# A change to a kernel

A Trainium2 kernel in Tile. Each change is traced through the code before it is run; then its result is given, and at the end why.

## The inputs

From the reference program:

~~~python
D_MODEL = 1024
BATCH = 1
SEQ = 256
DEPTH = 2
GRID_W = 64
CTX_LEN = 256
HEAD_DIM = 64
ROPE_BASE = 10000.0
RMS_EPS = 1e-6
GLA_HEADS = 4
GLA_DK = 32
GLA_DV = 64
GLA_LR = 16
GLA_NORMALIZER = 16.0
GLA_CHUNK = 64
DIFF_HEADS = 4
DIFF_HD = 64
DIFF_QB = 128
NA_HEADS = 4
NA_HD = 64
WIN_R = 8
WIN_C = 16
GLA_QK = GLA_HEADS * GLA_DK
GLA_V = GLA_HEADS * GLA_DV
DIFF_QK = DIFF_HEADS * 2 * DIFF_HD
DIFF_V = DIFF_HEADS * 2 * DIFF_HD
NA_W = NA_HEADS * NA_HD
MIX_WIDTH = GLA_V + DIFF_V + NA_W
IN_NAMES = ('gq', 'gk', 'gv', 'gg', 'gdf', 'gdb', 'dq', 'dk', 'dv', 'nq', 'nk', 'nv')
IN_SIZES = (GLA_QK, GLA_QK, GLA_V, GLA_V, GLA_LR, GLA_LR, DIFF_QK, DIFF_QK, DIFF_V, NA_W, NA_W, NA_W)
IN_COLS = sum(IN_SIZES)
FFN_DENSE = 2816
N_EXPERTS = 8
TOP_K = 2
FFN_EXPERT = 3584
N_DENSE = (DEPTH + 1) // 2
N_MOE = DEPTH // 2
kernel_name = 'hymba_gla_diff_natten_moe_prefix_dit'
_drawn_inputs = setup_inputs
def setup_inputs(seed: int = 0) -> dict:
    key = jax.random.key(seed)
    ks = jax.random.split(key, 24)
    f32 = jnp.float32
    nrm = lambda k, shape, s: jax.random.normal(k, shape, f32) * s
    D = D_MODEL
    return {
        'x': nrm(ks[0], (BATCH, SEQ, D), 1.0),
        'c': nrm(ks[1], (BATCH, D), 1.0),
        'ctx': nrm(ks[2], (BATCH, CTX_LEN, D), 1.0),
        'c_ctx': nrm(ks[3], (D,), 1.0),
        'w_mod': nrm(ks[4], (DEPTH, D, 6 * D), 0.5 * D ** -0.5),
        'b_mod': nrm(ks[5], (DEPTH, 6 * D), 0.01),
        'g_norm1': 1.0 + nrm(ks[6], (DEPTH, D), 0.1),
        'g_norm2': 1.0 + nrm(ks[7], (DEPTH, D), 0.1),
        'w_in': nrm(ks[8], (DEPTH, D, IN_COLS), D ** -0.5),
        'gla_w_dec_up': nrm(ks[9], (DEPTH, 2, GLA_LR, GLA_QK), GLA_LR ** -0.5),
        'gla_b_dec': nrm(ks[10], (DEPTH, 2, GLA_QK), 0.1),
        'gla_g_norm': 1.0 + nrm(ks[11], (DEPTH, GLA_DV), 0.1),
        'diff_lambda': nrm(ks[12], (DEPTH, 4, DIFF_HD), 0.1),
        'diff_g_norm': 1.0 + nrm(ks[13], (DEPTH, 2 * DIFF_HD), 0.1),
        'na_rpb': nrm(ks[14], (DEPTH, NA_HEADS, 2 * WIN_R - 1, 2 * WIN_C - 1), 0.1),
        'w_out': nrm(ks[15], (DEPTH, MIX_WIDTH, D), MIX_WIDTH ** -0.5),
        'w_ffn_gate': nrm(ks[16], (N_DENSE, D, FFN_DENSE), D ** -0.5),
        'w_ffn_up': nrm(ks[17], (N_DENSE, D, FFN_DENSE), D ** -0.5),
        'w_ffn_down': nrm(ks[18], (N_DENSE, FFN_DENSE, D), FFN_DENSE ** -0.5),
        'w_router': nrm(ks[19], (N_MOE, D, N_EXPERTS), D ** -0.5),
        'w_moe_gate': nrm(ks[20], (N_MOE, N_EXPERTS, D, FFN_EXPERT), D ** -0.5),
        'w_moe_up': nrm(ks[21], (N_MOE, N_EXPERTS, D, FFN_EXPERT), D ** -0.5),
        'w_moe_down': nrm(ks[22], (N_MOE, N_EXPERTS, FFN_EXPERT, D), FFN_EXPERT ** -0.5),
        'g_final': 1.0 + nrm(ks[23], (D,), 0.1),
    }
def setup_inputs(seed=0):
    import zlib
    import numpy as np
    out = dict(_drawn_inputs(seed))
    spreads = {}
    factors = {'b_mod': 3.014,
     'gla_b_dec': 6.884,
     'gla_g_norm': 3.104,
     'diff_lambda': 4.234,
     'na_rpb': 33.234}
    for name, (base, spread) in spreads.items():
        noise = np.random.default_rng([zlib.crc32(name.encode()), seed]).standard_normal(out[name].shape)
        drawn = base * np.exp(spread * noise) if base else spread * noise
        out[name] = __import__('jax').numpy.asarray(drawn.astype(out[name].dtype))
    for name, factor in factors.items():
        out[name] = (out[name] * factor).astype(out[name].dtype)
    return out
~~~

## The kernel

This version passes the check below. Parts that the changes do not touch are left out, as marked.

~~~python
import math
from contextlib import ExitStack
import numpy as np
import concourse.bass as bass
import concourse.tile as tile
from concourse import mybir
from concourse.bass import ds, ts
from concourse.masks import make_identity
from concourse._compat import with_exitstack
F32 = mybir.dt.float32
F32R = mybir.dt.float32r
U32 = mybir.dt.uint32
I32 = mybir.dt.int32
AF = mybir.ActivationFunctionType
ALU = mybir.AluOpType
AX = mybir.AxisListType
PSUM = bass.MemoryType.PSUM
P = 128
D = 1024
KD = 8
NL = 256
NT = 512
FD = 2816
FE = 3584
NE = 8
EPS = 1e-6
PRI = 1
FILLS = "21011010111002110010110011100|11|11100021101|00|2101101110212121110|2".split("|")
PF = (1, 3)
NBIG = 4
FB = 896
FK = FB // 128
CAPS = [P] * NBIG + [P // 2] * (NE - NBIG)
LN_EXP = "natural_log_exp_and_others"
C_GQ, C_GV, C_GD, C_DQ, C_DK, C_DV, C_NQ, C_NK, C_NV = 0, 256, 768, 800, 1312, 1824, 2336, 2592, 2848
TAB = {}
TAB_N = 0
# ... lines 38 to 41 left out
TAB_C = TAB["triu"][0]
TAB_D = TAB["scF"][0] - TAB_C
def host_consts():
    t = np.zeros((P, TAB_N), np.float32)
    def put(name, v):
        o, n = TAB[name]
        t[:, o:o + n] = np.asarray(v, np.float32).reshape(-1, n)
# ... lines 49 to 75 left out
    same = (p[:, None] // 64) == (p[None, :] // 64)
# ... lines 77 to 84 left out
):
# ... lines 86 to 91 left out
    def f32(ap):
        return ap.bitcast(F32)
    const = ctx.enter_context(tc.tile_pool(name="const", bufs=1))
    ident = const.tile([P, P], F32, name="ident")
    make_identity(nc, ident)
    ones = const.tile([P, P], F32, name="ones")
    nc.vector.memset(ones, 1.0)
    eps_t = const.tile([P, 1], F32, name="eps_t")
    nc.vector.memset(eps_t, EPS)
    res = ctx.enter_context(tc.tile_pool(name="res", bufs=1))
    xT = res.tile([P, KD, NT], F32, name="xT")
    vT = const.tile([P, 2, P], F32, name="vT")
    modT = [const.tile([P, 48, 2], F32, name=f"modT{l}") for l in range(2)]
    Sz = const.tile([P, KD, 32], F32, name="Sz")
    nc.gpsimd.memset(Sz, 0.0)
    big = ExitStack()
    wk = big.enter_context(tc.tile_pool(name="wk", bufs=2))
    hp = big.enter_context(tc.tile_pool(name="hp", bufs=1))
    wp = big.enter_context(tc.tile_pool(name="wp", bufs=2))
    pmm = big.enter_context(tc.tile_pool(name="pmm", bufs=2, space=PSUM))
    ptp = big.enter_context(tc.tile_pool(name="ptp", bufs=2, space=PSUM))
    psc = big.enter_context(tc.tile_pool(name="psc", bufs=4, space=PSUM))
    def tmp(name):
        return wk.tile([P, 512], F32, tag="t", name=name, bufs=8)
    def bank(pool, name):
        return pool.tile([P, 512], F32, tag="b", name=name)
    def load_w(dram, kk, n):
        w32 = wp.tile([P, 2048], F32, tag="w32", name="w32", bufs=3)
        wh = wp.tile([P, 2048], F32R, tag="wh", name="wh", bufs=2)
        wl = wp.tile([P, 2048], F32R, tag="wl", name="wl", bufs=2)
        m = kk * n
        with tc.high_priority(offset=PRI):
            nc.sync.dma_start(w32[:, :m].rearrange("p (k n) -> p k n", n=n), dram)
            act(wh[:, :m], w32[:, :m], AF.Copy)
            tt(wl[:, :m], w32[:, :m], f32(wh[:, :m]), ALU.subtract)
        return (wh[:, :m].rearrange("p (k n) -> p k n", n=n),
                wl[:, :m].rearrange("p (k n) -> p k n", n=n))
    def mm3(ps, stat, mov, first, last):
        (sh, sl), (mh, ml) = stat, mov
        mm(ps, lhsT=sh, rhs=mh, start=first, stop=False)
        mm(ps, lhsT=sh, rhs=ml, start=False, stop=False)
        mm(ps, lhsT=sl, rhs=mh, start=False, stop=last)
    nc.scalar.preload_act_table_set(LN_EXP)
    vrow = tmp("vrow")[:, 0:256].rearrange("p (j n) -> p j n", n=P)
    nc.vector.memset(vrow, 0.0)
    rows = lambda ap: ap.rearrange("(k p) -> k p", p=P)
    rows2 = lambda ap: ap.rearrange("l (k p) -> (l k) p", p=P)
    nc.sync.dma_start(vrow[0:8, 0, :], rows(c[0]))
    nc.scalar.dma_start(vrow[8:16, 0, :], rows(c_ctx))
# ... lines 141 to 149 left out
    sp = sps.enter_context(tc.tile_pool(name="sp", bufs=14))
    xld = []
    for t in range(4):
        xld.append(sp.tile([P, D], F32, tag="ld", name="xld"))
        nc.sync.dma_start(xld[t], (x if t < 2 else ctxt)[0, (t % 2) * P:(t % 2) * P + P, :])
    ssq0 = const.tile([P, 4], F32, name="ssq0")
    for t in range(4):
        jk = wp.tile([P, 1024], F32, tag="wmod", name="sqj", bufs=3)
# ... lines 158 to 176 left out
    sc_e = const.tile([P, 16], F32, name="sc_e")
# ... lines 178 to 182 left out
    def mod_finish(l, c0, ps, n):
        row = tmp("mrow")
        act(row[:, :n], ps[:, :n], AF.Copy)
        pt = bank(ptp, "ptmod")
        nq = n // P
        for q in range(nq):
            nc.tensor.transpose(pt[:, q * P:(q + 1) * P], row[:, q * P:(q + 1) * P], ident)
        mt = modT[l][:, c0 // P:c0 // P + nq, :]
        nc.vector.reduce_sum(mt, pt[:, :n].rearrange("p (q g s) -> p q s g", g=4, s=32)[:, :, 0:2, :], axis=AX.X)
        tt(mt, mt, bmT[l][:, c0 // P:c0 // P + nq].unsqueeze(2).to_broadcast([P, nq, 2]), ALU.add)
    def mod_cols(l, c0, n, pool=None):
        ps = bank(psc, "psmod")
        for k0 in (0, 4):
            if pool:
                w32 = pool.tile([P, D], F32, tag="ld", name="wmod0")
            else:
                w32 = wp.tile([P, 1024], F32, tag="wmod", name="wmod", bufs=3)
# ... lines 200 to 206 left out
    Amod = const.tile([P, 2, 2, KD, 2], F32, name="Amod")
    def make_A(l, n, ks=(0, 2, 4, 6)):
        g = (g1T if n == 0 else g2T)[l]
        o = 8 if n == 0 else 32
        for k in ks:
            a = Amod[:, l, n, k:k + 2]
            nc.vector.tensor_scalar_add(a, modT[l][:, o + k:o + k + 2, :], 1.0)
            tt(a, a, g[:, k:k + 2].unsqueeze(2).to_broadcast([P, 2, 2]), ALU.mult)
    def sumsq(acc, k, W):
        sq = tmp("sq")
        dst = acc[0] if k == 0 else sq
        act(dst[:, :W], xT[:, k, :W], AF.Square)
        if k == KD - 1:
            acc.append(sq)
        elif k:
            tt(acc[0][:, :W], acc[0][:, :W], sq[:, :W], ALU.add)
    def norm_rstd(acc, W):
        ps = bank(psc, "psn")
        for i in range(2):
            mm(ps[:, :W], lhsT=ones, rhs=acc[i][:, :W], start=i == 0, stop=i == 1)
        r = tmp("rstd")
        act(r[:, :W], ps[:, :W], AF.Ln, bias=eps_t, scale=1.0 / D)
        act(r[:, :W], r[:, :W], AF.Exp, scale=-0.5)
        return r
    def h_tiles():
        return (hp.tile([P, KD, NT], F32R, tag="hH", name="hH"),
                hp.tile([P, KD, NT], F32R, tag="hL", name="hL"))
    def norm_mod(l, n, r, W, h, ks=range(KD)):
        hH, hL = h
        o = 0 if n == 0 else 24
        for k in ks:
            t = tmp("nt")
            for s in range(W // NL):
                cs = slice(s * NL, s * NL + NL)
                sh = modT[l][:, o + k, s:s + 1]
                stt(t[:, cs], xT[:, k, cs], Amod[:, l, n, k, s:s + 1], r[:, cs], op0=ALU.mult, op1=ALU.mult)
                act(hH[:, k, cs], t[:, cs], AF.Identity, bias=sh)
                stt(hL[:, k, cs], t[:, cs], sh, f32(hH[:, k, cs]), op0=ALU.add, op1=ALU.subtract)
    def tb(name, src=None, base=0):
        o, n = TAB[name]
        return (src if src is not None else tab)[:, o - base:o - base + n]
    flip = [0]
    def copy_bal(dst, src, scale=None):
        flip[0] ^= 1
        if flip[0]:
            act(dst, src, AF.Copy, scale=1.0 if scale is None else scale)
        elif scale is None:
            nc.vector.tensor_copy(dst, src)
        else:
            nc.vector.tensor_scalar_mul(dst, src, scale)
    def win(l, c0, n):
        return w_in[l, :, c0:c0 + n].rearrange("(k p) n -> p k n", p=P)
    class FirstProj:
        def __init__(self, l, W):
            self.l, self.W = l, W
        def load(self):
            g32 = tmp("g32")[:, :256]
            g = wk.tile([P, 512], F32R, tag="t", name="gdw", bufs=8)
            nc.sync.dma_start(g32.rearrange("p (k n) -> p k n", n=32), win(self.l, C_GD, 32))
            gv = g.rearrange("p (k s n) -> p k s n", s=2, n=32)
            g3 = g32.rearrange("p (k n) -> p k n", n=32)
            act(gv[:, :, 0], g3, AF.Copy)
            tt(gv[:, :, 1], g3, f32(gv[:, :, 0]), ALU.subtract)
            self.ws = [g.rearrange("p (k n) -> p k n", n=64), load_w(win(self.l, C_GQ, 256), KD, 256)]
            self.ps = [bank(psc, "psp"), bank(pmm, "psp"), bank(pmm, "psp")]
        def load_v(self):
            self.wv = load_w(win(self.l, C_GV, 256), KD, 256)
        def run(self, h, ks):
            for k in ks:
                for j in range(2):
                    mm(self.ps[0][:64, :], lhsT=self.ws[0][:, k, :], rhs=h[j][:, k, :], start=k == 0 and j == 0, stop=k == KD - 1 and j == 1)
                for i, wc in ((1, self.W), (2, NT)):
                    m0, w = (i - 1) * P, self.ws[1]
                    mm3(self.ps[i][:, :wc], (w[0][:, k, m0:m0 + P], w[1][:, k, m0:m0 + P]),
                        (h[0][:, k, :wc], h[1][:, k, :wc]), k == 0, k == KD - 1)
        def out(self, dsts):
            for i, (d, n) in enumerate(zip(dsts, (64, P, P))):
                copy_bal(d[:n], self.ps[i][:n, :d.shape[1]])
# ... lines 285 to 303 left out
    def proj_tok(l, h, c0, ncols, tiles, dst, w0=None):
        hH, hL = h
        for b0 in range(0, ncols, 256):
            w = w0 or load_w(win(l, c0 + b0, 256), KD, 256)
            for t in tiles:
                ps = bank(pmm, "psq")
                for k in range(KD):
                    mm3(ps[:, :256], (hH[:, k, t * P:(t + 1) * P], hL[:, k, t * P:(t + 1) * P]),
                        (w[0][:, k, :], w[1][:, k, :]), k == 0, k == KD - 1)
                copy_bal(dst[:, t, b0:b0 + 256], ps[:, :256])
    def gla(l, h, fp, gqk, gv, gg, qdt, kit, stl, fill):
        full = l == 0
        QW = NT if full else NL
# ... lines 317 to 343 left out
        for d in range(2):
# ... lines 345 to 361 left out
            dec = wk.tile([P, 8], F32, tag="gdec", name="gdec")
# ... lines 363 to 384 left out
            S = None
            st = {}
            us = {}
            for tp in ((2, 0) if d == 0 else (2, 0)):
# ... lines 389 to 399 left out
                for n in order:
# ... lines 401 to 411 left out
                    S = Sn
# ... lines 413 to 416 left out
        for t in qt:
            parts = []
            for d in range(2):
# ... lines 420 to 424 left out
                am = (wk.tile([P, 512], F32, tag="att", name="gat", bufs=4) if d == 0 else tmp("gatb")).rearrange("p (h n) -> p h n", n=P)
# ... lines 426 to 432 left out
        for t in qt:
# ... lines 434 to 448 left out
            ss = wk.tile([P, 4], F32, tag="gss", name="gss")
# ... lines 450 to 458 left out
    def gla_mix(l, gg, mixH, mixL):
        for t in range(4 if l == 0 else 2):
            pt = bank(ptp, "pto")
            for j in range(2):
                nc.tensor.transpose(pt[:, j * P:(j + 1) * P], gg[:, t, j * P:(j + 1) * P], ident)
            pv = pt[:, :256].rearrange("p (j n) -> p j n", n=P)
            cs = slice(t * P, (t + 1) * P)
            act(mixH[:, 0:2, cs], pv, AF.Copy, scale=ggT[l])
            stt(mixL[:, 0:2, cs], pv, ggT[l], f32(mixH[:, 0:2, cs]), op0=ALU.mult, op1=ALU.subtract)
    def softmax_rows(ps, W, nsum, pe, col):
        mx = wk.tile([P, 1], F32, tag="mx", name="mx", bufs=6)
        nc.vector.tensor_reduce(mx, ps[:, :W], axis=AX.X, op=ALU.max, negate=True)
        act(pe[:, :W], ps[:, :W], AF.Exp, bias=mx, accum_out=nsum[:, col:col + 1])
    def transpose_keys(dst, qi, src, nk):
        pt = bank(ptp, "ptp")
        for kc in range(nk):
            nc.tensor.transpose(pt[:, kc * P:(kc + 1) * P], src[:, kc * P:(kc + 1) * P], ident)
        for j in range(0, nk, 2):
            copy_bal(dst[j // 2][:, :, qi * P:(qi + 1) * P],
                     pt[:, j * P:(j + 2) * P].rearrange("p (k n) -> p k n", n=P))
    def scores(name, q, k, W, q0, k0):
        ps = [bank(psc, name) for _ in range(2)]
        for m in range(2):
            r = slice(64 * m, 64 * m + 64)
            mm(ps[m][:, :W], lhsT=q[r, q0:q0 + P], rhs=k[r, k0:k0 + W], start=True, stop=True)
        return ps
    def rope(z, h0):
        pr = bank(psc, "psr")
        for j in range(2):
            mm(pr[:, j * NL:(j + 1) * NL], lhsT=tb("rot"), rhs=z[:, h0 + j, :NL], start=True, stop=True)
        t1 = tmp("rt1").rearrange("p (j n) -> p j n", n=NL)
        t2 = tmp("rt2").rearrange("p (j n) -> p j n", n=NL)
        tt(t1, z[:, h0:h0 + 2, :NL], tb("cos").unsqueeze(1).to_broadcast([P, 2, NL]), ALU.mult)
        tt(t2, pr.rearrange("p (j n) -> p j n", n=NL), tb("sin").unsqueeze(1).to_broadcast([P, 2, NL]), ALU.mult)
        tt(z[:, h0:h0 + 2, :NL], t1, t2, ALU.add)
    def diff(l, dq, dk, dv, heads, fill):
        for h in heads:
            for s in range(2 if l == 0 else 1):
                k0 = 0 if s == 0 else NL
                W = NT - k0
                nk = W // P
                aT = [wk.tile([P, 512], F32, tag="att", name="aT", bufs=4).rearrange("p (k n) -> p k n", n=NL)
                      for _ in range(nk // 2)]
                for qi in range(2):
                    pe = []
                    sm = wk.tile([P, 2], F32, tag="sm", name="sm", bufs=4)
# ... lines 505 to 527 left out
    def na_bias_load(l):
        nb = zp.tile([P, 2, 4, 4, 64], F32, tag="z5", name="nbias")
        base = rpb[l]
        for qi in range(2):
            for rr in range(2):
                for h in range(4):
                    src = bass.AP(base.tensor, base.offset + h * 465 + (4 + 2 * qi + rr) * 31 - 48,
                                  [[1, 64], [31, 4], [1, 64]])
                    nc.gpsimd.dma_start(nb[64 * rr:64 * rr + 64, qi, h], src)
        return nb
    def na_bias_mask(nb):
        nmask = tmp("nmask")
        nc.scalar.dma_start(nmask, k_tab[:, TAB["namask"][0]:TAB["namask"][0] + 512])
        bias = []
        for qi in range(2):
            bv = nb[:, qi].rearrange("p h r c -> p h (r c)")
            stt(bv, bv, 1.0, nmask[:, qi * NL:(qi + 1) * NL].unsqueeze(1).to_broadcast([P, 4, NL]),
                op0=ALU.mult, op1=ALU.add)
            bias.append(bv)
        return bias
    def na(l, nq, nk_, nv, bias, fill):
        began = False
        for s in range(2 if l == 0 else 1):
            k0 = 0 if s == 0 else NL
            W = NT - k0
            nk = W // P
            for hp_ in range(2):
                aTs = [[wk.tile([P, 512], F32, tag="att", name="nT", bufs=4).rearrange("p (k n) -> p k n", n=NL)
                        for _ in range(nk // 2)] for _ in range(2)]
                for qi in range(2):
                    ps2 = scores("psn_", nq[:, hp_], nk_[:, hp_], W, s * NL + qi * P, k0)
                    for hh in range(2):
# ... lines 560 to 562 left out
                        sm = wk.tile([P, 2], F32, tag="sm", name="smn", bufs=4)
# ... lines 564 to 579 left out
    def residual(ps, l, g0, m, W):
        for s in range(W // NL):
            cs = slice(s * NL, s * NL + NL)
            stt(xT[:, m, cs], ps[:, cs], modT[l][:, g0 + m, s:s + 1], xT[:, m, cs], op0=ALU.mult, op1=ALU.add)
    def mixer(l, h, fp, fill):
        nonlocal zp
        W = NT if l == 0 else NL
        zs = ExitStack()
        zr = ExitStack()
        zp = zs.enter_context(tc.tile_pool(name="zp", bufs=1, reuse_waits="tile"))
        zq = zr.enter_context(tc.tile_pool(name="zq", bufs=1, side="right", reuse_waits="tile"))
        gqk = zp.tile([P, W + NT], F32, tag="z0", name="gqk")
        gv = zp.tile([P, 4, 256], F32, tag="z1", name="gv")
        gg = zp.tile([P, W // P, 256], F32, tag="z2", name="gg")
        dq = zp.tile([P, 4, W], F32, tag="dq", name="dq")
        qdt = zp.tile([P, 2, W], F32, tag="z3", name="qdt")
        st0 = zp.tile([P, 7, 256], F32, tag="z5", name="st0")
        dk = zq.tile([P, 4, NT], F32, tag="dk", name="dk")
        dv = zq.tile([P, 4, NT], F32, tag="dv", name="dv")
        kit = zq.tile([P, 2, W], F32, tag="z4", name="kit")
        st1 = zq.tile([P, 7 if l == 0 else 6, 256], F32, tag="z6", name="st1")
# ... lines 601 to 617 left out
        nq = zp.tile([P, 2, W], F32, tag="z0", name="nq")
        nk_ = zp.tile([P, 2, NT], F32, tag="z3", name="nk")
        nv = zp.tile([P, 4, 256], F32, tag="z1", name="nv")
# ... lines 621 to 628 left out
        mH = hp.tile([P, KD, NT], F32R, tag="hH", name="mH")
        mL = hp.tile([P, KD, NT], F32R, tag="hL", name="mL")
        def split(ks):
            for k in ks:
                sv = dq[:, k - 2, :W] if k < 6 else nq[:, k - 6, :W]
                act(mH[:, k, :W], sv, AF.Copy)
                tt(mL[:, k, :W], sv, f32(mH[:, k, :W]), ALU.subtract)
# ... lines 636 to 643 left out
        for m2 in range(4):
            w = load_w(w_out[l, :, m2 * 256:m2 * 256 + 256].rearrange("(k p) n -> p k n", p=P), KD, 256)
            for mi in range(2):
# ... lines 647 to 652 left out
                sumsq(acc, m, W)
            if l == 1 and m2 in PF:
                prefetch(PF.index(m2))
        return acc
    def ffn(h, fill):
        hH, hL = h
        fs = ExitStack()
        fp = fs.enter_context(tc.tile_pool(name="fp", bufs=12))
        acc = None
        for f0, f1 in ((0, 12), (12, 22)):
            gs = []
            for fb in range(f0, f1, 2):
                wg = load_w(wf_g[0, :, fb * P:(fb + 2) * P].rearrange("(k p) n -> p k n", p=P), KD, 256)
                wu = load_w(wf_u[0, :, fb * P:(fb + 2) * P].rearrange("(k p) n -> p k n", p=P), KD, 256)
                for fi in range(2):
# ... lines 668 to 676 left out
                    gh = fp.tile([P, NT], F32R, tag="gh", name="gh")
                    gl = fp.tile([P, NT], F32R, tag="gl", name="gl")
# ... lines 679 to 696 left out
    def filler(todo, plan):
        plan = list(plan)
        def fill():
            for _ in range(int(plan.pop(0)) if plan else 0):
                if todo:
                    todo.pop(0)()
        return fill
    def pool(name, bufs=1, **kw):
        return ctx.enter_context(tc.tile_pool(name=name, bufs=bufs, reuse_waits="tile", **kw))
    mr32 = mpr = None
    ready = {}
    n_load = [0]
    wr = tab2 = None
    def open_ring():
        nonlocal mr32, wr, tab2
        mr32 = pool("mr32", 1, side="right")
        wr = mr32.tile([P, KD, 32], F32, name="wr")
        nc.gpsimd.memset(wr, 0.0)
        nc.gpsimd.dma_start(wr[:, :, 0:NE], w_router[0].rearrange("(k p) e -> p k e", p=P))
        tab2 = mr32.tile([P, TAB_D], F32, name="tab2")
        nc.gpsimd.dma_start(tab2, k_tab[:, TAB_C:TAB_C + TAB_D])
    def ring_tile(nm):
        return mr32.tile([P, 2048], F32, tag=nm, name="e32")
    def convert(i, w32, dram, kk, n, pl):
        wh = pl.tile([P, 2048], F32R, tag="wh", name="eh")
        wl = pl.tile([P, 2048], F32R, tag="wl", name="el")
# ... lines 723 to 727 left out
                nc.sync.dma_start(wv[:, :, hh], dv[:, :, hh])
        else:
            nc.sync.dma_start(w32.rearrange("p (k n) -> p k n", n=n), dram)
        st = 4 if i < 8 else (2 if i in (NE * 42 - 2, NE * 42 - 1) else 8)
        h3 = wh.rearrange("p (b n) -> p b n", n=256)
        l3 = wl.rearrange("p (b n) -> p b n", n=256)
        for a in range(0, 8, st):
            b = slice(a, a + st)
            act(h3[:, b], w[:, b], AF.Copy)
            tt(l3[:, b], w[:, b], f32(h3[:, b]), ALU.subtract)
        return wh, wl
    def prefetch(i):
        nonlocal mpr
        if i == 0:
            mpr = pool("mpr", 2, side="right")
        ready[i] = convert(i, ring_tile(f"r{i}"), wm_g[0, 0, i * 512:(i + 1) * 512, 0:512].rearrange("(k p) n -> p k n", p=P), 4, 512, mpr)
    zp = None
    pr = bank(psc, "psr")
    for t in range(4):
        mm(pr[:, t * P:(t + 1) * P], lhsT=ssq0[:, t:t + 1].to_broadcast([P, P]), rhs=ident, start=True, stop=True)
    r = tmp("rstd")
    act(r, pr, AF.Copy)
    h = h_tiles()
    fp = FirstProj(0, NT)
    def start_mods(k0):
        mod_cols(0, P * k0, 256, sp)
        mod_cols(0, D + P * k0, 256, sp)
    start_mods(0)
    fp.load()
    for k0 in (0, 2, 4, 6):
        make_A(0, 0, (k0,))
        norm_mod(0, 0, r, NT, h, range(k0, k0 + 2))
        if k0 < 6:
            start_mods(k0 + 2)
        else:
            fp.load_v()
        fp.run(h, range(k0, k0 + 2))
    lamb = tmp("lamb").rearrange("p (l f d) -> p l f d", l=2, f=4)
    nc.gpsimd.dma_start(lamb, lam_in.rearrange("(o l) f d -> o l f d", o=1).to_broadcast([P, 2, 4, 64]))
    lamc = const.tile([P, 2], F32, name="lamc")
    lprod = tmp("lprod")[:, 0:256].rearrange("p (f d) -> p f d", d=64)
    lv = lamb.rearrange("p l (a b) d -> p (l a) b d", b=2)
    tt(lprod, lv[:, :, 0, :], lv[:, :, 1, :], ALU.mult)
    lsum = const.tile([P, 4], F32, name="lsum")
    nc.vector.reduce_sum(lsum, lprod, axis=AX.X)
    act(lsum, lsum, AF.Exp)
    for l in range(2):
        li = 0.8 - 0.6 * math.exp(-0.3 * l)
        tt(lamc[:, l:l + 1], lsum[:, 2 * l + 1:2 * l + 2], lsum[:, 2 * l:2 * l + 1], ALU.subtract)
        nc.vector.tensor_scalar_add(lamc[:, l:l + 1], lamc[:, l:l + 1], -li)
    gdl = const.tile([P, 2], F32, name="gdl")
    for l in range(2):
        nc.vector.tensor_scalar_mul(gdl[:, l:l + 1], gdT[l], 1.0 - (0.8 - 0.6 * math.exp(-0.3 * l)))
    sps.close()
    tabp = big.enter_context(tc.tile_pool(name="tabp", bufs=1))
    tab = tabp.tile([P, TAB_C], F32, name="tab")
    nc.sync.dma_start(tab, k_tab[:, 0:TAB_C])
    mskF = tabp.tile([P, 2, P], U32, name="mskF")
    nc.sync.dma_start(mskF, k_mask)
    todo = [lambda j=j: mod_cols(0, 256 * j, 256) for j in range(8, 24)]
    todo += [lambda j=j: mod_cols(1, 256 * j, 256) for j in range(24)]
    acc = mixer(0, h, fp, filler(todo, FILLS[0]))
    make_A(0, 1)
    fill = filler(todo, FILLS[1])
    fill()
    r = norm_rstd(acc, NT)
    fill()
    h = h_tiles()
    norm_mod(0, 1, r, NT, h)
    acc = ffn(h, filler(todo, FILLS[2]))
    tc.keep_in_program_order(nc.scalar.preload_act_table_set(LN_EXP))
    make_A(1, 0)
    fill = filler(todo, FILLS[3])
    fill()
    r = norm_rstd(acc, NT)
    fill()
    h = h_tiles()
    norm_mod(1, 0, r, NT, h)
    fp = FirstProj(1, NL)
    fp.load()
    fp.load_v()
    fp.run(h, range(KD))
    acc = mixer(1, h, fp, filler(todo, FILLS[4]))
    fill = filler(todo, FILLS[5])
    make_A(1, 1)
    r = norm_rstd(acc, NL)
    fill()
    assert not todo
    for k in range(KD):
        t = tmp("nt2")[:, :NL]
        stt(t, xT[:, k, :NL], Amod[:, 1, 1, k, 0:1], r[:, :NL], op0=ALU.mult, op1=ALU.mult)
        act(xT[:, k, NL:NT], t, AF.Identity, bias=modT[1][:, 24 + k, 0:1])
    big.close()
    mp = pool("mp")
    mpc = pool("mpc")
    mp2 = pool("mp2")
    mpw = pool("mpw")
    mp3 = pool("mp3")
    pgu = pool("pgu", 1, space=PSUM)
    pdn = pool("pdn", 1, space=PSUM)
    pmt = pool("pmt", 2, space=PSUM)
    slots = {"w": lambda: mpw.tile([P, 2048], F32, tag="w32", name="e32"),
             "c": lambda: mpc.tile([P, 2048], F32, tag="w32", name="e32"),
             "xh": lambda: mp.tile([P, 2048], F32, tag="xeH0", name="e32"),
             "xl": lambda: mp.tile([P, 2048], F32, tag="xeL0", name="e32"),
             "xt": lambda: mp2.tile([P, 2048], F32, tag="xtk", name="e32"),
             "y": lambda: mp2.tile([P, 2048], F32, tag="y", name="e32"),
             "xc": lambda: xT[:, :, NL:NT]}
    first = ["r0", "r1", "r2", "w", "c", "r0", "r1", "xh", "xl", "xt", "y", "r2", "xc"]
    ring = ["w", "c", "r0", "r1", "xh", "xl", "xt", "y", "r2", "xc"]
    until = {"xc": 36, "xt": 42, "y": 42, "xh": 62, "xl": 62}
    htH = mp.tile([P, 2, D], F32R, name="htH")
    htL = mp.tile([P, 2, D], F32R, name="htL")
    S = mp.tile([P, 2, NE, P], F32R, name="S")
    gates = mp.tile([P, 2, NE], F32, name="gates")
    posm = mp.tile([P, 2, NE], F32, name="posm")
    lg = mp.tile([P, 2, NE], F32, name="lg")
    sel = mp.tile([P, 2, NE], F32, name="sel")
    sc1 = mp.tile([P, 4], F32, name="sc1")
    cnt = mp.tile([P, NE], F32, name="cnt")
    posp = mp.tile([P, 2, NE], F32, name="posp")
    gatp = mp.tile([P, 2, NE], F32, name="gatp")
    perm = mp.tile([P, NE, NE], F32, name="perm")
    base = mp.tile([P, NE], F32, name="base")
    ordi = mp.tile([P, NE], I32, name="ordi")
    cnti = mp.tile([P, 1], I32, name="cnti")
    ssq = mp.tile([P, 2], F32, name="ssq")
    rank = mp2.tile([P, 2, NE, 2, NE], F32, name="rank")
    lgT = mp2.tile([P, NL], F32, name="lgT")
    plg = bank(pmt, "plg")
    for k in range(KD):
        g = 32 * (k % 4)
        mm(plg[g:g + 32, :NL], lhsT=wr[:, k, :], rhs=xT[:, k, NL:NT], start=k < 4, stop=k >= 4, skip_group_check=True)
    act(lgT, plg[:, :NL], AF.Copy)
    plt = bank(pmt, "plt")
    for t in range(2):
        nc.tensor.transpose(plt[:, t * P:(t + 1) * P], lgT[:, t * P:(t + 1) * P], ident)
    hts = []
    hpt = []
    for q in range(2):
        for t in range(2):
            if q == 0:
                hpt.append(pgu.tile([P, 2, 512], F32, tag="pg" if t == 0 else "pu", name="pht"))
            pt = hpt[t][:, q]
            for k in range(4):
                nc.tensor.transpose(pt[:, k * P:(k + 1) * P], xT[:, 4 * q + k, NL + t * P:NL + (t + 1) * P], ident)
            hts.append((t, slice(q * 512, (q + 1) * 512), pt))
    nc.vector.reduce_sum(lg, plt[:, 0:2 * P].rearrange("p (t g s) -> p t s g", g=4, s=32)[:, :, 0:NE, :], axis=AX.X)
    a0 = lg.unsqueeze(2).to_broadcast([P, 2, NE, NE])
    a1 = lg.unsqueeze(3).to_broadcast([P, 2, NE, NE])
    tt(rank[:, :, :, 1], a0, a1, ALU.is_equal)
    tt(rank[:, :, :, 1], rank[:, :, :, 1],
       tb("eqlow", tab2, TAB_C).rearrange("p (o a b) -> p o a b", o=1, b=NE).to_broadcast([P, 2, NE, NE]), ALU.mult)
    tt(rank[:, :, :, 0], a0, a1, ALU.is_gt)
    nc.vector.reduce_sum(sel, rank, axis=AX.XY)
    ts_(sel, sel, 1.5, None, op0=ALU.is_lt)
    def split_h(i0, n):
        for t, cs, pt in hts[i0:i0 + n]:
            tc.keep_in_program_order(act(htH[:, t, cs], pt, AF.Copy))
            tc.keep_in_program_order(tt(htL[:, t, cs], pt, f32(htH[:, t, cs]), ALU.subtract))
    split_h(0, 1)
    ppos = bank(pmt, "ppos")
    mm(ppos[:, 0:16], lhsT=tb("triu", tab2, TAB_C), rhs=sel.rearrange("p t e -> p (t e)"), start=True, stop=False,
       skip_group_check=True)
    mm(ppos[:, 8:16], lhsT=ones, rhs=sel[:, 0, :], start=False, stop=True, skip_group_check=True)
    stt(posm, ppos[:, 0:16].rearrange("p (t e) -> p t e", e=NE), 1.0, sel, op0=ALU.add, op1=ALU.mult)
    def onehots(e0, n, pos):
        return tt(S[:, :, e0:e0 + n, :], tb("iota", tab2, TAB_C).rearrange("p (a b n) -> p a b n", a=1, b=1).to_broadcast([P, 2, n, P]),
           pos[:, :, e0:e0 + n].unsqueeze(3).to_broadcast([P, 2, n, P]), ALU.is_equal)
    def onehots_twice():
        n = NE - NBIG
        it = tb("iota", tab2, TAB_C)[:, 0:P // 2].rearrange("p (a b n) -> p a b n", a=1, b=1).to_broadcast([P, n, 2, P // 2])
        for t in range(2):
            tt(S[:, t, NBIG:NE, :].rearrange("p e (d n) -> p e d n", d=2), it,
               posp[:, t, NBIG:NE].rearrange("p (e a b) -> p e a b", a=1, b=1).to_broadcast([P, n, 2, P // 2]), ALU.is_equal)
    tc.keep_in_program_order(onehots(0, 1, posm))
    split_h(1, 3)
    nc.vector.reduce_max(sc1[:, 0:2], lg, axis=AX.X)
    tt(gates, lg, sc1[:, 0:2].unsqueeze(2).to_broadcast([P, 2, NE]), ALU.subtract)
    act(gates, gates, AF.Exp)
    tt(gates, gates, sel, ALU.mult)
    nc.vector.reduce_sum(sc1[:, 2:4], gates, axis=AX.X)
    nc.vector.reciprocal(sc1[:, 2:4], sc1[:, 2:4])
    tt(gates, gates, sc1[:, 2:4].unsqueeze(2).to_broadcast([P, 2, NE]), ALU.mult)
    xtk = mp2.tile([P, 2, D], F32, tag="xtk", name="xtk")
    ga2b, y32, gfb, ga2s = xT[:, 0:4, NL:NT], xT[:, 4:8, NL:NT], xT[:, 0:4, 0:NL], xT[:, 6:8, 0:NL]
    def part(ap, o):
        return ap[:, 2 * o:2 * o + 2]
    def half(ap):
        return ap.rearrange("p (a n) -> p a n", n=NL)
    def order_experts():
        pcnt = bank(pmt, "pcnt")
        for t in range(2):
            mm(pcnt[:, 0:NE], lhsT=ones, rhs=sel[:, t, :], start=t == 0, stop=t == 1)
        nc.vector.tensor_copy(cnt, pcnt[:, 0:NE])
        key = mp.tile([P, NE], F32, name="key")
        nc.vector.tensor_copy(key, cnt)
        nc.vector.memset(key[:, 0:1], 2.0 * NL)
        rk = mp.tile([P, NE, 2, NE], F32, name="rk")
        k0 = key.unsqueeze(1).to_broadcast([P, NE, NE])
        k1 = key.unsqueeze(2).to_broadcast([P, NE, NE])
        tt(rk[:, :, 1], k0, k1, ALU.is_equal)
        tt(rk[:, :, 1], rk[:, :, 1], tb("eqlow", tab2, TAB_C).rearrange("p (a b) -> p a b", b=NE), ALU.mult)
        tt(rk[:, :, 0], k0, k1, ALU.is_gt)
        rank1 = mp.tile([P, NE], F32, name="rank1")
        nc.vector.reduce_sum(rank1, rk, axis=AX.XY)
        nc.vector.tensor_scalar_add(rank1, rank1, 1.0)
        i8 = tb("iota", tab2, TAB_C)[:, 0:NE]
        tt(perm, rank1.unsqueeze(1).to_broadcast([P, NE, NE]), i8.unsqueeze(2).to_broadcast([P, NE, NE]), ALU.is_equal)
        for src, dst in ((posm, posp), (gates, gatp)):
            w = mp.tile([P, 2, NE, NE], F32, tag="pw", name="pw")
# ... lines 939 to 941 left out
    def order_index():
        i8 = tb("iota", tab2, TAB_C)[:, 0:NE]
        capr = tb("cap", tab2, TAB_C)
        w = mp.tile([P, 2, NE, NE], F32, tag="pw", name="pw")
        o = mp.tile([P, NE], F32, name="o")
# ... lines 947 to 952 left out
        over = mp.tile([P, NE], F32, name="over")
        tt(over, cnt, base, ALU.subtract)
        ov = mp.tile([P, 1], F32, name="ov")
# ... lines 956 to 959 left out
    def load_order():
        for p in range(1, NE):
            which[p] = nc.values_load(ordi[0:1, p:p + 1], engines=(mybir.EngineType.SP,), min_val=0, max_val=NE - 1)
    def add_x():
        for t in range(2):
            for q in range(2):
                pt = bank(pmt, "pxt")
                for k in range(4):
                    nc.tensor.transpose(pt[:, k * P:(k + 1) * P], xT[:, 4 * q + k, t * P:(t + 1) * P], ident)
                cs = slice(q * 512, (q + 1) * 512)
                tt(xtk[:, t, cs], xtk[:, t, cs], pt, ALU.add)
    def row_bc(dst, col):
        for q in range(2):
            pt = bank(pmt, "pbc")
            for k in range(4):
                mm(pt[:, k * P:(k + 1) * P], lhsT=col(4 * q + k).to_broadcast([P, P]), rhs=ident, start=True, stop=True)
            copy_bal(part(dst, q), half(pt))
    def slot32(i):
        if i < len(first):
            nm = first[i]
        else:
            nm = ring.pop(0)
            while i >= until.get(nm, i + 1):
                nm = ring.pop(0)
            ring.append(nm)
        return slots[nm]() if nm in slots else ring_tile(nm)
    def load_e(dram, kk, n):
        i = n_load[0]
        n_load[0] += 1
        wh, wl = ready[i] if i in ready else convert(i, slot32(i), dram, kk, n, (mpr, mpr, mpc)[i % 3])
        return wh.rearrange("p (k n) -> p k n", n=n), wl.rearrange("p (k n) -> p k n", n=n)
    def xe_tiles(g):
        return [mp.tile([P, KD, 256], F32R, tag=f"xe{c}{g}", name=f"xe{c}") for c in "HL"]
# ... lines 993 to 1006 left out
    def gather_small():
        n = (NE - NBIG) * (P // 2)
        xs = mp.tile([P, KD, n], F32, tag="xeH1", name="xs")
        for m in range(0, KD, 2):
            pt = bank(pmt, "pga")
            for mi in range(2):
                for i, (src, t) in enumerate(((htH, 0), (htL, 0), (htH, 1), (htL, 1))):
                    mm(pt[:, mi * n:(mi + 1) * n], lhsT=src[:, t, (m + mi) * P:(m + mi + 1) * P],
                       rhs=S[:, t, NBIG:NE, 0:P // 2], start=i == 0, stop=i == 3)
            copy_bal(xs[:, m:m + 2, :], pt.rearrange("p (m n) -> p m n", n=n))
        return xs
    def gate_up(w_ap, xe, j, ps):
        for half in range(2):
            w = load_e(w_ap[half * 512:(half + 1) * 512, j * 512:(j + 1) * 512].rearrange("(k p) n -> p k n", p=P), 4, 512)
            for k in range(4):
                mm3(ps, (xe[0][:, 4 * half + k, :], xe[1][:, 4 * half + k, :]), (w[0][:, k, :], w[1][:, k, :]),
                    half == 0 and k == 0, half == 1 and k == 3)
        return ps
    def act_mul(pg, pu):
        g = mp2.tile([P, 512], F32, tag="eg", name="eg", bufs=2)
        act(g, pg, AF.Silu)
        tt(g, g, pu, ALU.mult)
        return g
    def g_T(g):
        pt = bank(pmt, "pgt")
        for q in range(4):
            nc.tensor.transpose(pt[:, q * P:(q + 1) * P], g[:, q * P:(q + 1) * P], ident)
        gh = mp2.tile([P, 4, P], F32R, tag="gth", name="gth", bufs=2)
        gl = mp2.tile([P, 4, P], F32R, tag="gtl", name="gtl", bufs=2)
        pv = pt.rearrange("p (q n) -> p q n", n=P)
        act(gh, pv, AF.Copy)
        tt(gl, pv, f32(gh), ALU.subtract)
        return gh, gl
    NJ = FE // 512
    def down(w_ap, gt, j, pds):
        for half in range(2):
            w = load_e(w_ap[j * 512 + half * 256:j * 512 + (half + 1) * 256, :].rearrange("(k p) n -> p k n", p=P), 2, D)
            for k in range(2):
                q = 2 * half + k
                for (sh, mh, a, z) in ((0, 0, True, False), (0, 1, False, False), (1, 0, False, True)):
                    for o in range(2):
                        mm(pds[o], lhsT=gt[sh][:, q, :], rhs=w[mh][:, k, o * 512:(o + 1) * 512],
                           start=a and j == 0 and q == 0, stop=z and j == NJ - 1 and q == 3)
    def down_cols(w_ap, gt, pds, o):
        r0 = (NJ - 1) * 512
        w = load_e(w_ap[r0:r0 + 512, o * 512:(o + 1) * 512].rearrange("(k p) n -> p k n", p=P), 4, 512)
        for q in range(4):
            mm3(pds[o], (gt[0][:, q, :], gt[1][:, q, :]), (w[0][:, q, :], w[1][:, q, :]), False, q == 3)
    def scatter_pre(Sf, gate_col):
        pt = bank(pmt, "pst")
        for t in range(2):
            nc.tensor.transpose(pt[:, t * P:(t + 1) * P], f32(Sf(t)), ident)
        for t in range(2):
            mm(pt[:, 256:257], lhsT=f32(Sf(t)), rhs=gate_col(t), start=t == 0, stop=t == 1)
        ST = mp2.tile([P, 256], F32R, tag="ST", name="ST", bufs=2)
        nc.vector.tensor_copy(ST, pt[:, 0:256])
        gs = mp.tile([P, 1], F32, tag="gs", name="gs", bufs=2)
        nc.vector.tensor_copy(gs, pt[:, 256:257])
        return ST, gs, mp2.tile([P, 2, D], F32R, tag="y", name="yHL")
    def scatter_half(sc, pds, o, first=False):
        ST, gs, yHL = sc
        yo = part(y32, o)
        cs = slice(o * 512, (o + 1) * 512)
        yH, yL = yHL[:, 0, cs], yHL[:, 1, cs]
        stt(yo, half(pds[o]), gs, part(ga2b, o), op0=ALU.mult, op1=ALU.mult)
        act(half(yH), yo, AF.Copy)
        tt(half(yL), yo, half(f32(yH)), ALU.subtract)
        for t in range(2):
            py = bank(pmt, "py")
            mm(py, lhsT=ST[:, t * P:(t + 1) * P], rhs=yH, start=True, stop=False)
            mm(py, lhsT=ST[:, t * P:(t + 1) * P], rhs=yL, start=False, stop=True)
            if first:
                copy_bal(xtk[:, t, cs], py)
            else:
                tt(xtk[:, t, cs], xtk[:, t, cs], py, ALU.add)
    def expert(xe, wg, wu, wd, Sf, gate_col, tail, hooks=None, first=False, end=None):
        pds = None
        prev = None
        pgs, pus = [pgu.tile([P, 2, 512], F32, tag=tag, name=tag) for tag in ("pg", "pu")]
        for j in range(NJ):
            pg = gate_up(wg, xe, j, pgs[:, j % 2])
            if prev is not None:
                gt = g_T(prev)
            elif tail:
                tail[0]()
            pu = gate_up(wu, xe, j, pus[:, j % 2])
            g = act_mul(pg, pu)
            if prev is not None:
                if pds is None:
                    pds = [pdn.tile([P, 512], F32, tag=f"pd{o}", name="pd") for o in range(2)]
                down(wd, gt, j - 1, pds)
            elif tail:
                tail[1]()
            prev = g
            for f in (hooks or {}).get(j, ()):
                f()
        last = []
        def t0():
            last.append(g_T(prev))
        def t1():
            if end:
                tc.keep_in_program_order(nc.scalar.preload_act_table_set(LN_EXP))
                sc = scatter_pre(Sf, gate_col)
                new_xg()
                for o in range(2):
                    down_cols(wd, last[0], pds, o)
                    scatter_half(sc, pds, o)
                    end(o)
                return
            down(wd, last[0], NJ - 1, pds)
            sc = scatter_pre(Sf, gate_col)
            for o in range(2):
                scatter_half(sc, pds, o, first)
        return t0, t1
    def load_raw(dram, kk, n):
        i = n_load[0]
        n_load[0] += 1
        w32 = slot32(i)
        assert len(w32.shape) == 2
        wv = w32[:, :kk * n].rearrange("p (k n) -> p k n", n=n)
        nc.sync.dma_start(wv, dram)
        return wv
    def expert_small(xs, wg, wu, wd, e, tail, hooks, end=None):
        H = P // 2
        xv = xs[:, :, (e - NBIG) * H:(e - NBIG + 1) * H]
        pd = [None]
        HB = FB // 2
        NB = FE // FB
        def g_Ts(g):
            pt = bank(pmt, "pgt")
            for q in range(FK):
                nc.tensor.transpose(pt[:, q * H:(q + 1) * H], g[0:H, q * P:(q + 1) * P], ident[0:H, 0:H])
            gt = mp2.tile([P, FK, H], F32, tag="gts", name="gts")
            copy_bal(gt, pt[:, 0:FK * H].rearrange("p (q n) -> p q n", n=H))
            return gt
        def down_s(gt, j):
            if pd[0] is None:
                pd[0] = pdn.tile([P, 512], F32, tag=f"pd{e % 2}", name="pds")
            for q0 in range(0, FK, 2):
                kn = min(2, FK - q0)
                r0 = j * FB + q0 * P
                w = load_raw(wd[r0:r0 + kn * P, :].rearrange("(k p) n -> p k n", p=P), kn, D)
                for k in range(kn):
                    q = q0 + k
                    for o in range(2):
                        mm(pd[0][H * o:H * o + H, :], lhsT=gt[:, q, :], rhs=w[:, k, o * 512:(o + 1) * 512],
                           start=j == 0 and q == 0, stop=j == NB - 1 and q == FK - 1, skip_group_check=True)
        prev = None
        for j in range(NB):
            ps = pgu.tile([P, 2, 512], F32, tag=("pg", "pu")[j % 2], name="pgs")
            for c in range(KD // 2):
                ws = [load_raw(w_ap[c * 256:(c + 1) * 256, j * FB:(j + 1) * FB].rearrange("(k p) n -> p k n", p=P), 2, FB)
                      for w_ap in (wg, wu)]
                for k in range(2):
                    kk = 2 * c + k
                    for b in range(2):
                        for o in range(2):
                            mm(ps[H * o:H * o + H, b, 0:HB], lhsT=xv[:, kk, :], rhs=ws[o][:, k, b * HB:(b + 1) * HB],
                               start=kk == 0, stop=kk == KD - 1, skip_group_check=True)
                if c == 1:
                    if prev is not None:
                        gt = g_Ts(prev)
                    elif tail:
                        tail[0]()
            g = mp2.tile([P, FB], F32, tag="es", name="es")
            for b in range(2):
                gv = g[0:H, b * HB:(b + 1) * HB]
                act(gv, ps[0:H, b, 0:HB], AF.Silu)
                tt(gv, gv, ps[H:P, b, 0:HB], ALU.mult)
            if prev is not None:
                down_s(gt, j - 1)
            elif tail:
                tail[1]()
            prev = g
            for f in (hooks or {}).get(j, ()):
                f()
        last = []
        def t0():
            last.append(g_Ts(prev))
        def t1():
            if end:
                tc.keep_in_program_order(nc.scalar.preload_act_table_set(LN_EXP))
                new_xg()
            down_s(last[0], NB - 1)
            pt = bank(pmt, "pst")
            for t in range(2):
                nc.tensor.transpose(pt[:, t * P:(t + 1) * P], f32(S[:, t, e, :]), ident)
            for t in range(2):
                mm(pt[:, 256:257], lhsT=f32(S[:, t, e, :]), rhs=gatp[:, t, e:e + 1], start=t == 0, stop=t == 1)
            ST = mp2.tile([P, 256], F32, tag="ST", name="STs", bufs=2)
            nc.vector.tensor_copy(ST, pt[:, 0:256])
            gs = mp.tile([P, 1], F32, tag="gs", name="gs", bufs=2)
            nc.vector.tensor_copy(gs, pt[:, 256:257])
            yo = part(y32, e % 2)
            stt(yo, half(pd[0]), gs, ga2s, op0=ALU.mult, op1=ALU.mult)
            keep = tc.keep_in_program_order if end else lambda i: i
            pys = {}
            if end:
                spare = [pgu.tile([P, 2, 512], F32, tag=tag, name="py") for tag in ("pg", "pu")]
            for t in range(2):
                for o in range(2):
                    py = spare[o][:, t] if end else bank(pmt, "py")
                    mm(py, lhsT=ST[H * o:H * o + H, t * P:(t + 1) * P], rhs=yo[H * o:H * o + H], start=True, stop=True)
                    pys[t, o] = py
                for o in range(2):
                    cs = slice(o * 512, (o + 1) * 512)
                    keep(tt(xtk[:, t, cs], xtk[:, t, cs], pys[t, o], ALU.add))
            if end:
                end()
        return t0, t1
    xg = None
    def new_xg():
        nonlocal xg
        xg = mp.tile([P, 2, D], F32, tag="xeH0", name="xg")
    ssq4 = mp.tile([P, 2, 2], F32, name="ssq4")
    junk = xT[:, 4:6, 0:NL]
    def squares():
        for t in range(2):
            for o in range(2):
                act(junk, half(xtk[:, t, o * 512:(o + 1) * 512]), AF.Square, accum_out=ssq4[:, t, o:o + 1])
        for t in range(2):
            for o in range(2):
                cs = slice(o * 512, (o + 1) * 512)
                tc.keep_in_program_order(tt(half(xg[:, t, cs]), half(xtk[:, t, cs]), part(gfb, o), ALU.mult))
    def finish():
        tt(ssq, ssq4[:, :, 0], ssq4[:, :, 1], ALU.add)
        act(ssq, ssq, AF.Ln, bias=eps_t, scale=1.0 / D)
        act(ssq, ssq, AF.Exp, scale=-0.5)
        for t in range(2):
            for o in range(2):
                cs = slice(o * 512, (o + 1) * 512)
                xo = xg[:, t, cs]
                if o == 0:
                    act(xo, xo, AF.Copy, scale=ssq[:, t:t + 1])
                else:
                    nc.vector.tensor_scalar_mul(xo, xo, ssq[:, t:t + 1])
                (nc.scalar if o == 0 else nc.sync).dma_start(out[0, t * P:(t + 1) * P, cs], xo)
    def gather_at(e, n, xe, o=0):
        return gather(lambda t: S[:, t, e:e + n, :].rearrange("p e n -> p (e n)"), n * P, xe, o)
    xes = {}
    x01 = xe_tiles(1)
    gather_at(0, 1, x01)
    def gather_pair():
        xes[2] = gather_at(2, 2, xe_tiles(0))
    def gather_rest():
        xes[NBIG] = gather_small()
    def stack_ga2():
        for o in range(2):
            hs = slice(64 * o, 64 * o + 64)
            nc.vector.tensor_copy(ga2s[hs], part(ga2b, o)[hs])
    plan = {(0, 1): [order_experts], (0, 2): [order_index, lambda: onehots(1, 1, posp)], (0, 4): [lambda: gather_at(1, 1, x01, P), load_order],
            (0, 6): [lambda: row_bc(ga2b, lambda k: modT[1][:, 40 + k, 0:1])],
            (1, 1): [lambda: onehots(2, 2, posp)], (1, 4): [gather_pair],
            (2, 3): [add_x], (2, 5): [stack_ga2],
            (3, 1): [onehots_twice], (3, 4): [gather_rest],
            (4, 3): [lambda: row_bc(gfb, lambda k: gfT[:, k:k + 1])]}
    tail = None
    for e in range(NE):
        if e == 0:
            ws = [w[0, 0] for w in (wm_g, wm_u, wm_d)]
        else:
            ws = [w[0, ds(which[e], 1)].rearrange("o a b -> (o a) b") for w in (wm_g, wm_u, wm_d)]
        hooks = {j: f for (ee, j), f in plan.items() if ee == e}
        if e >= NBIG:
            tail = expert_small(xes[NBIG], *ws, e, tail, hooks, squares if e == NE - 1 else None)
            continue
        xe, h = (x01, e * P) if e < 2 else (xes[2], (e - 2) * P)
        xv = (xe[0][:, :, h:h + P], xe[1][:, :, h:h + P])
        gt_ = gates if e == 0 else gatp
        tail = expert(xv, *ws, lambda t, e=e: S[:, t, e, :], lambda t, e=e, g=gt_: g[:, t, e:e + 1], tail, hooks, e == 0)
    tail[0]()
    tail[1]()
    finish()
    cv = nc.values_load(cnti[0:1, 0:1], min_val=0, max_val=NL)
    with tc.If(cv > 0):
        pc = mp3.tile([P, 2], F32, name="pc")
        gc = mp3.tile([P, 2], F32, name="gc")
        bc = mp3.tile([P, 1], F32, name="bc")
        S2 = mp3.tile([P, 2, P], F32R, name="S2")
        xe2 = xe_tiles(1)
        for blk in range(2):
            with tc.For_i(0, NE, 1) as ei:
                nc.vector.tensor_copy(pc, posm[:, :, ds(ei, 1)].rearrange("p t o -> p (t o)"))
                nc.vector.tensor_copy(gc, gates[:, :, ds(ei, 1)].rearrange("p t o -> p (t o)"))
                nc.vector.tensor_copy(bc, base[:, ds(ei, 1)])
                ts_(pc, pc, bc, float(P * blk), op0=ALU.subtract, op1=ALU.subtract)
                for t in range(2):
                    ts_(S2[:, t, :], tb("iota", tab2, TAB_C), pc[:, t:t + 1], None, op0=ALU.is_equal)
                gather(lambda t: S2[:, t, :], P, xe2)
                xv = (xe2[0][:, :, 0:P], xe2[1][:, :, 0:P])
                sq_ = lambda w: w[0, ds(ei, 1)].rearrange("o a b -> (o a) b")
                for f in expert(xv, sq_(wm_g), sq_(wm_u), sq_(wm_d), lambda t: S2[:, t, :], lambda t: gc[:, t:t + 1], None):
                    f()
        new_xg()
        squares()
        finish()
_INS = ['x', 'c', 'ctx', 'c_ctx', 'w_mod', 'b_mod', 'g_norm1', 'g_norm2', 'w_in', 'gla_w_dec_up', 'gla_b_dec',
        'gla_g_norm', 'diff_lambda', 'diff_g_norm', 'na_rpb', 'w_out', 'w_ffn_gate', 'w_ffn_up', 'w_ffn_down',
        'w_router', 'w_moe_gate', 'w_moe_up', 'w_moe_down', 'g_final']
_OUTS = [((1, 256, 1024), 'float32')]
def kernel(**inputs):
    import numpy as _np
    import concourse.bacc as _bacc
    import concourse.tile as _tile
    from concourse import mybir as _mybir
    from concourse.bass_utils import run_bass_kernel_spmd as _run
    nc = _bacc.Bacc("TRN2", target_bir_lowering=False, num_devices=1)
    arrays, args = {}, []
    vals = {name: inputs[name] for name in _INS}
    vals['k_tab'], vals['k_mask'] = host_consts()
    for name, v in vals.items():
        a = _np.ascontiguousarray(v)
        arrays[f"in_{name}_dram"] = a
        args.append(nc.dram_tensor(f"in_{name}_dram", a.shape, _mybir.dt.from_np(a.dtype), kind="ExternalInput").ap())
    for i, (shape, dtype) in enumerate(_OUTS):
        dt = _mybir.dt.from_np(_np.dtype(dtype))
        args.append(nc.dram_tensor(f"out_{i}_dram", shape, dt, kind="ExternalOutput").ap())
    with _tile.TileContext(nc) as tc:
        hybrid_backbone_kernel(tc, *args)
    r = _run(nc, [arrays], core_ids=[0])
    got = tuple(r.results[0][f"out_{i}_dram"] for i in range(len(_OUTS)))
    return got[0]
~~~

## The check

Each version is built for the chip and then run in the instruction-level simulator with its race detector on. The run must end, and the outputs must be finite and agree with the reference within bounds. A version can fail by a data race, a semaphore race, a deadlock, NaN or inf, wrong values, a read of memory that it has not written, or a refusal by the build. The simulator fills memory that was never written with NaN and refuses most reads of bytes that still belong to an earlier tile. Tile gives a tile its slot at its first write; tiles of one tag take their slots in the order in which the code first writes them, while other ready work may be reordered; a deadlock over slots is found when the kernel is built. The race detector takes semaphore waits and drains, with what follows from them, as order. Queue order serves between TensorE's matmuls and transposes, except in the row-tile case below; on another engine it does not order a compute instruction's write after an earlier compute instruction's read, whatever the distance. It also counts as data races, when nothing orders them, two engines on one PSUM bank and 32-partition quadrant, reads included; two matmuls from different row tiles of one tiling mode into one bank and quadrant; and two Pool instructions in which different Q7 cores both read or both write the same 16 partitions, the cores being counted from each operand's start partition. A wait on an engine's compute instruction covers its earlier compute instructions. Most reads of SBUF or PSUM bytes last written under another tensor's name are refused, padding included.

## Change 1, to the kernel above

~~~diff
--- before.py
+++ after.py
@@ -828,6 +828,11 @@
     pmt = pool("pmt", 2, space=PSUM)
     slots = {"w": lambda: mpw.tile([P, 2048], F32, tag="w32", name="e32"),
              "c": lambda: mpc.tile([P, 2048], F32, tag="w32", name="e32"),
+             "mh": lambda: mpr.tile([P, 2048], F32, tag="wh", name="e32"),
+             "ml": lambda: mpr.tile([P, 2048], F32, tag="wl", name="e32"),
+             "ch": lambda: mpc.tile([P, 2048], F32, tag="wh", name="e32"),
+             "cl": lambda: mpc.tile([P, 2048], F32, tag="wl", name="e32"),
+             "xm": lambda: mp.tile([P, 2048], F32, tag="xeL1", name="e32"),
              "xh": lambda: mp.tile([P, 2048], F32, tag="xeH0", name="e32"),
              "xl": lambda: mp.tile([P, 2048], F32, tag="xeL0", name="e32"),
              "xt": lambda: mp2.tile([P, 2048], F32, tag="xtk", name="e32"),
@@ -1153,6 +1158,8 @@
                            start=j == 0 and q == 0, stop=j == NB - 1 and q == FK - 1, skip_group_check=True)
         prev = None
         for j in range(NB):
+            if e == NBIG and j == 1:
+                ring.extend(["mh", "ml", "mh", "ml", "ch", "cl"])
             ps = pgu.tile([P, 2, 512], F32, tag=("pg", "pu")[j % 2], name="pgs")
             for c in range(KD // 2):
                 ws = [load_raw(w_ap[c * 256:(c + 1) * 256, j * FB:(j + 1) * FB].rearrange("(k p) n -> p k n", p=P), 2, FB)
~~~

### Trace

1. The diff, hunk by hunk.
   - Hunk 1 adds five `slots` entries: `mh`/`ml` (pool `mpr`, tags `wh`/`wl`), `ch`/`cl` (pool `mpc`, tags `wh`/`wl`) and `xm` (`mp`, tag `xeL1`). All are [P, 2048] F32.
   - Hunk 2: at `e == NBIG and j == 1` in `expert_small`, `ring` grows by mh, ml, mh, ml, ch, cl.

2. `xm`: is it ever drawn? `first`, `ring` and the `extend` list do not hold it, so its lambda is never called. Dead entry.

3. Space and builder rules. `convert` already makes `wh` and `wl` as [P, 2048] F32R in `(mpr, mpr, mpc)[i % 3]`. The new tiles have the same 8192 bytes per partition under the same tags. No pool grows. `mpr = pool("mpr", 2, ...)` has two slots per tag; `mpc = pool("mpc")` has one, by `def pool(name, bufs=1, **kw)`.

4. State of the ring at the extension.
   - Loads 0..12 come from `first`. From 13 on the ring turns; xc drops at 42, xt and y at 48, xh and xl at 67 (their first draws past the `until` limits). Five names remain, and 67=r2, 68=w, 69=c, 70=r0, 71=r1, period 5.
   - Big experts take 7·6 = 42 loads each, 168 in all. Expert 3's last two fall in the tail run in expert 4's j=0, along with its 8 gate/up loads. So `j == 1` starts at i = 166+8+2 = 176.
   - (176−67) mod 5 = 4, so 176 draws r1. The ring is now r1, r2, w, c, r0, mh, ml, mh, ml, ch, cl, period 11. `until.get(nm, i + 1)` never drops a new name.

5. Small-expert loads: can the raw users stall? `load_raw` draws one tile, writes it with `nc.sync.dma_start(wv, dram)`, and matmuls read it. At i=181 (mh) the tile needs an `mpr` `wh` slot last held by a converted tile, whose readers are matmuls of expert 3 or its tail, all traced earlier. i=185 (ch) needs `mpc`'s only `wh`, likewise held by earlier work. No converted tile is made between 176 and the end of the small experts, because `expert_small` calls only `load_raw`. Its reads stay inside `w32[:, :kk * n]` (1792, 2048 or 1024 columns), just written under that name. PE reads F32 from SBUF, which is legal. This phase closes.

6. Who draws from the ring afterwards? The block under `with tc.If(cv > 0)` calls `expert(...)` with `load_e`, so `convert(i, slot32(i), ...)` runs again. The extension is never undone. That body is traced and scheduled whatever `cv` is at run time.
   - Each small expert takes 4·(8+4) = 48 loads, 192 for four, so the body starts at i = 168+192 = 360. The constant `NE * 42` = 336 in `convert` only chooses chunk size; 334 and 335 fall among raw loads, so it does not matter.

7. First loads of the body. 360−176 = 184 = 11·16+8.
   - i=360 draws ring index 8, `ml`. 360 % 3 = 0, so the pool is `mpr`: raw tile in one `wl` slot, converted `wl` in the other. Two slots suffice once earlier readers end.
   - i=361 draws `ch`, 361 % 3 = 1, `mpr`: raw in `mpc` `wh`, outputs in `mpr`. Fine.
   - i=362 draws `cl`, 362 % 3 = 2, `mpc`: raw tile in `mpc` tag `wl`, and `wl = pl.tile([P, 2048], F32R, tag="wl", name="el")` is also `mpc` `wl`, with one slot.

8. Can load 362 proceed?
   - The DMA is the raw tile's first write and takes the only `mpc` `wl` slot.
   - `act(h3[:, b], w[:, b], AF.Copy)` takes `mpc` `wh`, free once 361's raw tile has been read.
   - `tt(l3[:, b], w[:, b], f32(h3[:, b]), ALU.subtract)` is the first write of `el`, so it needs the `wl` slot. That slot is released only after every accessor of the raw tile, and this `tt` is one of them. It waits on itself.
   - Part of `convert` (lines 723 to 727) is left out, but the printed `act` and `tt` both read `w`, the view of the loaded data. Nothing printed frees the raw tile earlier.

9. Would another rotation avoid it? 11 and 3 are coprime, so `ch`/`cl` meet `i % 3 == 2` within 33 loads, and each body takes 42. `ch` at i=383 (383 % 3 = 2) repeats the cycle through `wh`: the `act` writes the slot it reads from. A small miscount in step 4 cannot save the version.

10. Races, NaN and stale data: the new accesses are ordinary tile writes and reads whose dependencies Tile tracks, and none of them reaches a PSUM bank. Nothing is met before the slot cycle, which slot allocation finds on any schedule. The forecast is a deadlock over the single `wl` slot of `mpc`, reported while the kernel is built, in the overflow block's third weight load.

Verdict before the run: it deadlocks (chance of passing: 4 in 100).

### Result

The version deadlocked.

~~~text
DeadlockException: Deadlock detected!
Tile el_13378 (needed by I-13381, InstTensorTensor from kernel.py::737) is waiting for a slot of tag 'wl' of pool 'mpc' (bufs=1); all of that tag's slots are held by e32_13376.
Tile eh_13434 (needed by I-13437, InstActivation from kernel.py::736) is waiting for a slot of tag 'wh' of pool 'mpc' (bufs=1); all of that tag's slots are held by eh_13377.
Tile eh_13479 (needed by I-13482, InstActivation from kernel.py::736) is waiting for a slot of tag 'wh' of pool 'mpr' (bufs=2); all of that tag's slots are held by eh_13395, eh_13461.
If the tiles on a line above must be live at the same time, raise bufs= for their tag or give some of them another tag.
  line 1331, in kernel: with _tile.TileContext(nc) as tc:
~~~

## Trying a fix

Step 8 found it: load 362 draws `cl`, so raw tile e32_13376 holds the one `mpc` `wl` slot that el_13378 needs for I-13381, line 737, which itself reads e32_13376. eh_13434 waits behind eh_13377, load 362's other output, and the `mpr` line follows likewise.

~~~diff
--- before.py
+++ after.py
@@ -1286,4 +1286,5 @@
     finish()
     cv = nc.values_load(cnti[0:1, 0:1], min_val=0, max_val=NL)
+    ring[:] = [nm for nm in ring if nm not in ("mh", "ml", "ch", "cl")]
     with tc.If(cv > 0):
         pc = mp3.tile([P, 2], F32, name="pc")
~~~

The small experts keep all six added draws, where only `load_raw` runs. The overflow block, which converts again, draws from r1, r2, w, c, r0, none sharing a tag with `wh` or `wl`, so no output waits on its own source. The rotation starts at r1 instead of r0, but each name has its own slot. No pool grows. The remaining risk is a fault in the raw phase that the deadlock hid. Chance of passing: 90 in 100.

The patched version passed the check.

The run confirms that the build finds slots for the whole kernel and that the check passes; the patched version was not run on a chip. The patch cures the fault for the check. It gives up the added slots in the overflow block only; dropping the names right after the loop over `NE` should serve as well, though no run tried it. The try's "the `mpr` line follows likewise" is a likely reading, which no run tested alone.

## Why change 1 failed

One slot of a tag cannot hold a raw tile and the converted tile made from it, since the converted tile's first write must still read the raw one. The rule comes from the code and the message. Before the change no name left in `ring` by then used a tag that `convert` writes. The unused `"xm"` entry has no part in it.

On a chip. The build stops while the instructions are being ordered, so no program exists and nothing reaches a chip.

The trace in hindsight. The forecast was right, with the right cause. Steps 4, 6, 7 and 8 decided it, and recounting gives the same numbers. Step 8 touched the left-out part of `convert` but rested on the printed `tt`; the result settles that nothing there frees the raw tile. Step 9's case at i = 383 was not run on its own, because the build stopped first. The patched version keeps the added names for the small experts and passes, which bears out step 5: their raw loads do work from these slots.

To carry over. When a rotation of load buffers gains names that alias the output tags of a convert step, follow the rotation into every later caller, a block under `tc.If` included, and compare the slots of each tag with the raw and converted tiles that must be live together.
